# A change to a kernel

A Trainium2 kernel in raw Bass. Each change is traced through the code before it is run; then its result is given, and at the end why.

## The inputs

From the reference program:

~~~python
D_MODEL = 1024
BATCH = 1
SEQ = 512
DEPTH = 2
HEAD_DIM = 64
GROUP_HEADS = 4
GROUP_WIDTH = GROUP_HEADS * HEAD_DIM
N_GROUPS = 4
MIX_WIDTH = N_GROUPS * GROUP_WIDTH
BLOCK = 128
NEG_INF = -1e30
FOX_H = GROUP_HEADS
FOX_BIAS_INIT = 3.0
MLA_H = GROUP_HEADS
MLA_Q_RANK = D_MODEL // 4
MLA_KV_RANK = D_MODEL // 8
MLA_NOPE = HEAD_DIM
MLA_ROPE = HEAD_DIM // 2
MLA_V = HEAD_DIM
ROPE_THETA = 10000.0
SB_H = GROUP_HEADS
SWA_H = GROUP_HEADS
SWA_KV_H = 2
WINDOW = 128
D_FF = ((8 * D_MODEL + 767) // 768) * 256
ALPHA = (2.0 * DEPTH) ** 0.25
BETA = (8.0 * DEPTH) ** -0.25
SPLIT_SIZES = (
    FOX_H * HEAD_DIM, FOX_H * HEAD_DIM, FOX_H * HEAD_DIM, FOX_H,
    MLA_Q_RANK, MLA_KV_RANK, MLA_ROPE,
    SB_H * HEAD_DIM, SB_H * HEAD_DIM, SB_H * HEAD_DIM,
    SWA_H * HEAD_DIM, SWA_KV_H * HEAD_DIM, SWA_KV_H * HEAD_DIM,
)
IN_WIDTH = sum(SPLIT_SIZES)
MIX_WIDTH_2 = D_MODEL
DA_WIDTH = MIX_WIDTH_2 // 2
SC_WIDTH = MIX_WIDTH_2 // 4
DA_HEAD_DIM = 64
Q_BLOCK = 128
def setup_inputs(seed=0):
    out = dict(first_inputs(seed))
    for name, value in second_inputs(seed + 1).items():
        if name != "x":
            out[name + "_2"] = value
    return out
def setup_inputs(seed=0):
    import zlib
    import numpy as np
    out = dict(_drawn_inputs(seed))
    spreads = {}
    factors = {'fox_b_f': 26.392,
     'mla_g_q': 8.0,
     'mla_g_kv': 4.183,
     'swa_sinks': 3.68,
     'mix_g': 2.832,
     'ffn1_norm_2': 4.28,
     'lam_k1_2': 5.857,
     'lam_k2_2': 8.0,
     'subln_gain_2': 20.45,
     'lru_conv_b_2': 13.626,
     'lru_ba_2': 170.939,
     'lru_bx_2': 64.0,
     'ffn2_norm_2': 6.345,
     'final_norm_2': 21.102,
     'mix_norm_2': 3.077,
     'lru_wa_2': 3.109}
    for name, (base, spread) in spreads.items():
        noise = np.random.default_rng([zlib.crc32(name.encode()), seed]).standard_normal(out[name].shape)
        drawn = base * np.exp(spread * noise) if base else spread * noise
        out[name] = __import__('jax').numpy.asarray(drawn.astype(out[name].dtype))
    for name, factor in factors.items():
        out[name] = (out[name] * factor).astype(out[name].dtype)
    return out
~~~

## The kernel

This version passes the check below. Parts that the changes do not touch are left out, as marked.

~~~python
from contextlib import ExitStack, contextmanager
import math
import numpy as np
import concourse.bass as bass
from concourse import mybir
F32 = mybir.dt.float32
F32R = mybir.dt.float32r
ALU = mybir.AluOpType
ACT = mybir.ActivationFunctionType
AX = mybir.AxisListType
P = 128
D = 1024
S = 512
DEPTH = 2
HD = 64
DC = D // P
TT = S // P
FF = 2816
FC = FF // P
# ... lines 20 to 23 left out
SLOTS = 4
UNIT = 8 * P
# ... lines 26 to 33 left out
C2 = dict(ffn1=0, mix=8, ffn2=16, sc_w=24, lru_w=30, lru_b=38, ba=40, bx=42, lam=44, subln=46,
          final=47, lq1=55, lk1=56, lq2=57, lk2=58)
# ... lines 36 to 40 left out
LN_HALVED = dict(ln1=DC - 2, ln2=DC - 1)
LN_SOURCE = dict(ln1=("wo",), ln2=("ffn", "down"))
def ln_parts(tag):
    first = LN_HALVED[tag]
# ... lines 45 to 52 left out
GROUP_ITEMS = 2 * TT
# ... lines 54 to 59 stand in the diff
    item = item_at(n)
# ... lines 61 to 63 left out
def turned_at(i):
    return i * (i + 1) // 2
def group_at(n, behind):
    g, at = divmod(n - GROUP_ITEMS - behind, GROUP_ITEMS)
# ... lines 68 to 71 left out
        lo, hi = max(m * T5W, bank * S), min((m + 1) * T5W, (bank + 1) * S)
# ... lines 73 to 101 left out
        for key in mine:
# ... lines 103 to 106 left out
    def done(self, key, n=1):
        assert key not in self.events, (self.name, key)
# ... lines 109 to 113 left out
    def number(self, key, rounds=None):
# ... lines 115 to 117 left out
        value, loops = known[self.name][key]
# ... lines 119 to 122 left out
    def after(self, key, rounds=None):
        return self.sem, self.number(key, rounds)
# ... lines 125 to 130 left out
        (start, _), (later, loops) = known[self.name][first], known[self.name][again]
        name, _, i = self.counts.loops[-1]
# ... lines 133 to 135 left out
    def slot(self, key, depth):
        if not self.counts.known:
            return 0
        value, loops = self.counts.known[self.name][key]
        assert all(each % depth == 0 for each, _ in loops.values()), (self.name, key, loops)
        return (value - self.credit - 1) % depth
def build(nc, t, known):
    counts = Counts(known)
    loop = counts.loop
    with ExitStack() as ctx:
        def sb(name, shape, dt=F32):
            return ctx.enter_context(nc.sbuf_tensor(name, shape, dt))
        def overlay(*entries):
            with ExitStack() as scope:
                return [scope.enter_context(nc.sbuf_tensor(*entry)) for entry in entries]
        counts.signals = []
        def signal(name, credit=0):
            s = Signal(counts, ctx.enter_context(nc.semaphore(name)), name, credit)
            counts.signals.append(s)
            return s
        resid = sb("resid", [P, DC, S])
# ... lines 157 to 159 left out
        ident = sb("ident", [P, P])
# ... lines 161 to 163 left out
        ones = sb("ones", [P, P])
        zero = sb("zero", [P, 2])
        par1 = sb("par1", [P, N1])
        par2 = sb("par2", [P, N2 + 2])
        small = sb("small", [P, 128])
        cum = sb("cum", [4, S])
        sb("to_line", [P, 8])
        scale_by, diag = overlay(("scale_by", [P, S], F32), ("diag", [P, 4 * TT, P], F32))
        aug_k, aug_q = overlay(("aug_k", [P, S], F32R), ("aug_q", [P, 4, S], F32R))
        ln_shift, ln_sum, ln_squares, ln_square = overlay(
# ... lines 174 to 183 stand in the diff
         lat_hi, lat_lo) = overlay(
# ... lines 185 to 189 left out
        _, probs, probs_t = overlay(("kept_through_attention", [P, 30, S], F32), ("probs", [P, 8, S], F32),
# ... lines 191 to 205 stand in the diff
            ("bucket_r", [P, T5W], F32R), ("t5_row", [P, 8, T5W], F32))
# ... lines 207 to 209 left out
        bank_s = [ctx.enter_context(nc.psum_tensor(f"bank_s{i}", [P, S], F32)) for i in range(4)]
        stat_bank = bank_s[3]
# ... lines 212 to 216 left out
        rel_in = signal("rel_in")
        x_in = [signal(f"x_in{c}") for c in range(DC)]
        par_in = signal("par_in")
        par2_in = signal("par2_in")
        t5_out = signal("t5_out")
        out_done = signal("out_done")
        fills = signal("fills")
        hi_split = signal("hi_split")
        w_split = signal("w_split", SLOTS)
        w_used = signal("w_used", SLOTS)
        sums = signal("sums")
        scores_ready = signal("scores_ready")
        turned = signal("turned")
        a_read = signal("a_read", 2)
        s_read = signal("s_read", 4)
        x_hi = signal("x_hi")
        squared = signal("squared")
        rooted = signal("rooted")
# ... lines 235 to 237 left out
        v_read = signal("v_read", 2)
        x_lo = signal("x_lo")
        value = signal("value")
        centered = signal("centered")
        scaled = signal("scaled")
        diag_ready = signal("diag_ready")
# ... lines 244 to 247 left out
        dve_step = signal("dve_step")
# ... lines 249 to 271 left out
                    pool.wait_ge(w_used.sem, w_split.before(("unit", u))[1])
                    pool.tensor_tensor(zero[:, 1:2], zero[:, 0:1], zero[:, 0:1], ALU.add)
                    pool.tensor_copy(w_hi[:, u, :], raw[:, u, :]).then_inc(*hi_split.done(("unit", u)))
# ... lines 275 to 278 left out
        def _(pe):
            def a_bank(key):
                pe.wait_ge(*a_read.before(key))
                return bank_a[a_read.slot(key, 2)]
            def v_bank(key):
                pe.wait_ge(*v_read.before(key))
                return bank_v[v_read.slot(key, 2)]
# ... lines 286 to 288 left out
            def unit(key):
                pe.wait_ge(w_split.sem, w_used.number(key))
                return w_used.slot(key, SLOTS)
            def mm3(out, lhs_hi, lhs_lo, rhs_hi, rhs_lo, first, last):
                pe.matmul(out, lhs_hi, rhs_hi, start=first, stop=False)
                pe.matmul(out, lhs_hi, rhs_lo, start=False, stop=False)
                return pe.matmul(out, lhs_lo, rhs_hi, start=False, stop=last)
            def w_tile(u, k, n=P):
                return w_hi[:, u, k * n:(k + 1) * n], w_lo[:, u, k * n:(k + 1) * n]
# ... lines 298 to 305 left out
            def is_split(tag):
                return lambda c: x_lo.after((tag, c))
# ... lines 308 to 321 left out
            def token_sums(key, source, n=0, bank=stat_bank):
                for tile in range(TT):
                    mm = pe.matmul(bank[:, n + tile:n + tile + 1], source[:, tile * P:(tile + 1) * P],
                                   ones[:, 0:1], start=True, stop=True, skip_group_check=True)
                mm.then_inc(*sums.done(key))
            def spread(tag, groups=1, diagonal=diag):
                for g in range(groups):
                    pe.wait_ge(*diag_ready.after((tag, g)))
                    pe.matmul(bank_s[g][:, :], ones[:, :], diagonal[:, g * TT:(g + 1) * TT, :], start=True, stop=True
                              ).then_inc(*sums.done((tag, "spread", g)))
# ... lines 332 to 334 left out
            def early_sums(tag, ready, source):
                pe.wait_ge(*ready)
                token_sums((tag, "sum"), source, 0, a_bank(tag))
# ... lines 338 to 425 left out
            def turn(key, source, n):
                pe.wait_ge(*probs_ready.after(key))
                b = a_bank(key)
# ... lines 429 to 453 stand in the diff
# ... lines 454 to 456 left out
                for h in PAIRS[tag][p]:
                    pe.wait_ge(*a_read.after((tag, h, TT - 1)))
# ... lines 459 to 546 left out
            def attention():
                scores = dict(fox=fox_scores, mla=mla_scores, stick=stick_scores, swa=swa_scores)
                for n in range(len(STREAM) + TURN_LAG + 1):
# ... lines 550 to 558 left out
                    if item_at(m):
                        tag, p, i = item_at(m)
                        for k, h in enumerate(PAIRS[tag][p]):
# ... lines 562 to 571 stand in the diff
                    n, cut = (i + 1) * P, slice(i * P, (i + 1) * P)
                    lo = max(i - 1, 0) * P
                    banks = s_banks([("diff", h, i, m) for m in range(2)])
                    for m, b in enumerate(banks):
                        pe.matmul(b[:, 0:n], mix2[half(m), h, cut], da_k[half(m), h, 0:n], start=True, stop=True)
                    for m, b in enumerate(banks):
                        pe.matmul(b[:, lo:n], ident_r[:, :], t5_hi[:, 2 * h + m, 256 - (n - lo):256],
                                  start=False, stop=True, skip_group_check=True)
# ... lines 580 to 589 stand in the diff
            pe.wait_ge(*dve_step.after("rel_lo"))
# ... lines 591 to 644 left out
            with loop(pe, "layer2", DEPTH):
# ... lines 646 to 653 left out
                for n in range(2):
# ... lines 655 to 690 stand in the diff
        @block.scalar
        def _(act):
            def a_bank(key):
                return bank_a[a_read.slot(key, 2)]
            def split_hi(tag, c, source, dest=xn_hi):
                act.activation(dest[:, c, :], source, ACT.Copy).then_inc(*x_hi.done((tag, c)))
            def split_hi_half(tag, c, s, source):
                act.activation(xn_hi[:, c, HALVES[s]], source, ACT.Copy).then_inc(*x_hi.done((tag, c, s)))
            def square(key, source, out):
                act.activation(out, source, ACT.Square).then_inc(*squared.done(key))
            def root(tag, groups):
                act.wait_ge(*dve_step.after((tag, "var")))
                act.activation(small[:, 16:16 + groups * TT], small[:, 0:groups * TT], ACT.Sqrt
                               ).then_inc(*rooted.done(tag))
            def copy_bank(key, ready, out, rows=slice(0, P), n=S, func=ACT.Copy, **kw):
                act.wait_ge(*ready.after(key))
                act.activation(out, a_bank(key)[rows, 0:n], func, **kw).then_inc(*a_read.done(key))
            def apply_norm(tag, groups, per, dest):
                for c in range(groups * per):
                    last = c % per == per - 1
                    act.wait_ge(*(scaled if last else value).after((tag, c)))
                    split_hi(tag, c, work[:, c % 4, :], dest)
# ... lines 713 to 716 left out
            def keep_sums(key, g):
                act.wait_ge(*sums.after((key, "sum")))
                act.activation(small[:, g * TT:(g + 1) * TT], a_bank(key)[:, 0:TT], ACT.Copy).then_inc(*a_read.done(key))
# ... lines 720 to 785 left out
            def exp_item(key, slot, n, item):
                act.wait_ge(*row_max.after(key))
# ... lines 788 to 802 stand in the diff
                tag, p, i = item_at(m)
                lo, n = first_block(tag, i), i + 1 - first_block(tag, i)
# ... lines 805 to 918 left out
            act.wait_ge(*par2_in.after("first"))
            act.wait_ge(*x_lo.after(("ln2", DC - 1, 1)))
            gained("first", C2["ffn1"], lambda c: None)
            with loop(act, "layer2", DEPTH) as l:
                ffn_scaled("ffn1", "rms1")
                gained("rms2", C2["mix"], lambda c: act.wait_ge(*v_read.after(("ffn1", "down", c))))
                root("rms2", 1)
                act.dma_start(lru_w[:, :, :], t["lru_w"][l]).then_inc(*par_in.done("lru_w", 16))
                t5 = da_v[:, :, :].rearrange("p t c -> p (t c)").rearrange("p (m k) -> p m k", k=256)
                act.dma_start(t5, t["t5_skewed"]).then_inc(*par_in.done("tables2", 16))
                for n in range(2):
                    copy_bank(("lg", n), w_used, lru_g[:, n, :])
                for n in range(2):
                    copy_bank(("scc", n), w_used, sc_c[:, n, :])
# ... lines 933 to 940 stand in the diff
                act.activation(small[:, 96:98], lam, ACT.Abs).then_inc(*act_step.done("lam_abs"))
                act.wait_ge(*act_step.after("lam_abs"))
# ... lines 943 to 950 stand in the diff
                                  bias=par2[:, C2[column] + c:C2[column] + c + 1])
                act.wait_ge(*a_read.after(("gate", "i", 1)))
                act.wait_ge(*dve_step.after("s8"))
                for c in range(2):
                    act.activation(lru_a[:, c, :], gate_r[:, c, :], ACT.Exp, scale=small[:, 104 + c:105 + c]
                                   ).then_inc(*act_step.done(("lru_a", c)))
                    act.activation(gate_r[:, c, :], gate_r[:, c, :], ACT.Tanh, scale=small[:, 102 + c:103 + c]
                                   ).then_inc(*act_step.done(("tanh", c)))
                for c in range(2):
                    act.wait_ge(*dve_step.after(("mult2", c)))
                    act.activation(gate_r[:, c, :], gate_r[:, c, :], ACT.Sqrt).then_inc(*act_step.done(("mult", c)))
# ... lines 962 to 988 stand in the diff
                ffn_scaled("ffn2", "rms3")
                act.wait_ge(*par2_in.after("next"))
                gained("next", C2["ffn1"], lambda c: act.wait_ge(*v_read.after(("ffn2", "down", c))))
            root("final", 1)
        @block.vector
        def _(dve):
            def v_bank(key):
                return bank_v[v_read.slot(key, 2)]
            def step(ins, key):
                ins.then_inc(*dve_step.done(key))
                dve.wait_ge(*dve_step.after(key))
            def split_lo(tag, c, source, hi=xn_hi, lo=xn_lo):
                dve.wait_ge(*x_hi.after((tag, c)))
                dve.tensor_tensor(lo[:, c, :], source, hi[:, c, :].bitcast(F32), ALU.subtract
                                  ).then_inc(*x_lo.done((tag, c)))
# ... lines 1004 to 1014 left out
            def inverse_root(tag, groups, n, eps, source=stat_bank):
                dve.tensor_scalar(small[:, 0:groups * TT], source[:, 0:groups * TT], 1.0 / n, eps,
                                  ALU.mult, ALU.add).then_inc(*dve_step.done((tag, "var")))
                inverse(tag, groups)
# ... lines 1019 to 1058 left out
            def times_factor(out, signalled, ready, source=None):
                dve.wait_ge(*ready)
                dve.tensor_tensor(out, out if source is None else source, scale_by[:, :], ALU.mult).then_inc(*signalled)
# ... lines 1062 to 1123 left out
                dve.tensor_tensor(work[:, 3, :], resid[:, 0, :], resid[:, 1, :], ALU.add).then_inc(*added.done((tag, "first")))
# ... lines 1125 to 1363 left out
            with loop(dve, "layer2", DEPTH):
# ... lines 1365 to 1376 left out
                for c in range(2):
# ... lines 1378 to 1380 left out
                    for d in (1, 2, 3):
                        ins = dve.scalar_tensor_tensor(out=xr[:, c, d:S], in0=lru_x[:, c, 0:S - d], scalar=w(3 - d),
                                                       in1=xr[:, c, d:S], op0=ALU.mult, op1=ALU.add)
                        step(ins, ("lconv", c, d) if d < 3 else ("xr", c))
                for n in range(2):
                    key = ("scx", n)
                    times_factor(sc_c[:, n, :], dve_step.done(("scc", n)), a_read.after(("scc", n)))
                    times_factor(sc_x[:, n, :], v_read.done(key), w_used.after(key), v_bank(key)[:, :])
# ... lines 1389 to 1404 stand in the diff
                dve.wait_ge(*act_step.after("lam_exp"))
# ... lines 1406 to 1420 left out
                dve.tensor_scalar(small[:, 126:127], small[:, 68:69], par2[:, N2:N2 + 1], None, ALU.subtract
# ... lines 1422 to 1432 stand in the diff
                    step(dve.tensor_scalar(lru_x[:, c, :], gate_r[:, c, :], 1.0, None, ALU.add), ("t1", c))
# ... lines 1434 to 1439 stand in the diff
                    step(dve.tensor_tensor(xr[:, c, :], xr[:, c, :], gate_r[:, c, :], ALU.mult), ("b", c))
# ... lines 1441 to 1443 left out
                    dve.tensor_tensor(mix2[:, 6 + c, :], lru_x[:, c, :], lru_g[:, c, :], ALU.mult
                                      ).then_inc(*dve_step.done(("mix2", 6 + c)))
                for tile in (1, 3):
# ... lines 1447 to 1453 stand in the diff
                            key, k = ("diff", h, i, m), 32 + 2 * (n % 8) + m
# ... lines 1455 to 1457 left out
                    if 1 <= n <= len(heads):
                        h, i = heads[n - 1]
                        w, k, slot = (i + 1) * P, 2 * ((n - 1) % 8), (n - 1) % 4 * 2
                        dve.wait_ge(*s_read.after(("diff", h, i, 1)))
# ... lines 1462 to 1465 left out
                                               None, ALU.mult), ("p0", h, i))
# ... lines 1467 to 1485 stand in the diff
                dve.wait_ge(*par2_in.after("next"))
                down("ffn2", lambda c: gained_lo("next", C2["ffn1"], c))
            factor("final")
            for c in range(DC):
                dve.scalar_tensor_tensor(out=resid[:, c, :], in0=resid[:, c, :], scalar=col(par2, C2, "final", c),
                                         in1=scale_by[:, :], op0=ALU.mult, op1=ALU.mult).then_inc(*scaled.done(("final", c)))
# ... lines 1492 to 1494 left out
def _proj_units(w):
    return [_cols_unit(w[:, c:c + P]) for c in range(0, w.shape[1], P)]
def _row_units(w):
    per = UNIT // w.shape[1]
    return [w[n * per * P:(n + 1) * per * P].reshape(per, P, -1).transpose(1, 0, 2).reshape(P, UNIT)
            for n in range(DC // per)]
# ... lines 1501 to 1508 left out
def _units(a):
# ... lines 1510 to 1516 left out
        first = np.zeros((D, P), np.float32)
# ... lines 1518 to 1536 left out
        out += _proj_units(wo) + _ffn_units(a["w_gate"][l], a["w_up"][l], a["w_down"][l])
# ... lines 1538 to 1546 stand in the diff
    return np.stack(out).reshape(UNITS // SLOTS, SLOTS, P, UNIT)
def _parameters(a):
    pairs = [0, 2, 1, 3]
    par1 = np.zeros((DEPTH, P, N1), np.float32)
    par2 = np.zeros((DEPTH + 1, P, N2 + 2), np.float32)
    lru_w = np.zeros((DEPTH, P, 4, P), np.float32)
# ... lines 1553 to 1582 left out
    par2[DEPTH] = par2[DEPTH - 1]
    return par1, par2, lru_w
def _tables():
    at = np.arange(P)
# ... lines 1587 to 1605 left out
    return dict(ident=np.eye(P, dtype=f32), mask=causal, strict=strict,
                bucket_of=bucket_of, rope=np.ascontiguousarray(rope), alibi=np.ascontiguousarray(alibi))
def arrays(inputs):
    a = {k: np.asarray(v) for k, v in inputs.items()}
    par1, par2, lru_w = _parameters(a)
# ... lines 1611 to 1613 left out
def program(nc, ins):
    t = {name: nc.dram_tensor(f"in_{name}", a.shape, F32, kind="ExternalInput").ap() for name, a in ins.items()}
    t["out"] = nc.dram_tensor("out_0", (P, DC, S), F32, kind="ExternalOutput").ap()
    rows = nc.dram_tensor("t5_rows", (8, P, T5W), F32, kind="Internal")
# ... lines 1618 to 1623 left out
    ins = arrays(inputs)
# ... lines 1625 to 1633 left out
~~~

## The check

Each version is built for the chip and then run in the instruction-level simulator with its race detector on. The run must end, and the outputs must be finite and agree with the reference within bounds. A version can fail by a data race, a semaphore race, a deadlock, NaN or inf, wrong values, a read of memory that it has not written, or a refusal by the build. The simulator fills memory that was never written with NaN and refuses most reads of bytes that still belong to an earlier tile.

## Change 1, to the kernel above

~~~diff
--- before.py
+++ after.py
@@ -54,6 +54,22 @@
 FILLERS = (("sq", 0), ("sq", 1), ("sk", 0), ("sk", 1), ("sv", 0), ("sv", 1), ("sv", 2), ("sv", 3),
            ("wq", 0), ("wq", 1), "wk")
 OUT_CHUNK = dict(fox=0, mla=2, stick=4, swa=6)
+DIFF_ITEMS = [(h, i) for h in range(4) for i in range(TT)]
+DIFF_LAG = 2
+DIFF_FILLERS = ((("k2", 1), 0, 2), (("q2", 2), 2, 4), (("k2", 2), 4, 6), (("q2", 3), 6, 8), (("k2", 3), 8, 10),
+                (("scb", 0), 10, 13), (("scb", 1), 13, 16))
+OPEN_ENDS = 3
+EARLY_CHUNKS = ((6, 7), (4, 5))
+def diff_filler_chunks(n):
+    for key, begin, end in DIFF_FILLERS:
+        if begin <= n < end:
+            at = [DC * k // (end - begin) for k in range(end - begin + 1)]
+            return key, range(at[n - begin], at[n - begin + 1])
+    return None, ()
+def diff_filler_ended(n):
+    return next((key for key, _, end in DIFF_FILLERS if end == n), None)
+def head_ending_at(n):
+    return DIFF_ITEMS[n][0] if 0 <= n < len(DIFF_ITEMS) and DIFF_ITEMS[n][1] == TT - 1 else None
 def item_at(n):
     return STREAM[n] if 0 <= n < len(STREAM) else None
 def pair_ending_at(n):
@@ -174,10 +190,10 @@
             ("ln_shift", [P, S], F32), ("ln_sum", [P, S], F32), ("ln_squares", [P, S], F32),
             ("ln_square", [P, 2, S], F32))
         tails, = overlay(("tails", [P, 4, S], F32))
+        _, t5_lo = overlay(("factor_kept", [P, S], F32), ("t5_lo", [P, 8, 256], F32R))
         sb("place_of_factors", [P, 5 * S])
         work = sb("work", [P, 4, S])
         xn_hi, xn_lo = overlay(("xn_hi", [P, DC, S], F32R), ("xn_lo", [P, DC, S], F32R))
-        probs2_t, probs2 = overlay(("probs2_t", [P, 2, TT, S], F32), ("probs2", [P, 8, S], F32))
         sb("place_of_xn", [P, 2 * DC * S])
         h_hi, h_lo = overlay(("h_hi", [P, FC, S], F32R), ("h_lo", [P, FC, S], F32R))
         (qmix, fox_k, fox_v, sb_k, sw_v, swa_k, mla_q, mla_k, mla_v, alibi, cq, rope,
@@ -191,15 +207,19 @@
                                     ("probs_t", [P, 2, turned_at(TT), P], F32))
         lat_diag = qmix[:, 4:6, :].rearrange("p c (t k) -> p (c t) k", k=P)
         group_squares = fox_k
-        (mix2, da_k, da_v, sc_c, sc_x, sc_b, lru_x, lru_g, xr, gate_r, gate_i, lru_a, lru_w, t5_hi, t5_lo) = overlay(
-            ("mix2", [P, DC, S], F32), ("da_k", [P, 4, S], F32), ("da_v", [P, TT, S], F32),
-            ("sc_c", [P, 2, S], F32), ("sc_x", [P, 2, S], F32), ("sc_b", [P, 2, S], F32),
-            ("lru_x", [P, 2, S], F32), ("lru_g", [P, 2, S], F32), ("xr", [P, 2, S], F32),
-            ("gate_r", [P, 2, S], F32), ("gate_i", [P, 2, S], F32), ("lru_a", [P, 2, S], F32),
-            ("lru_w", [P, 4, P], F32), ("t5_hi", [P, 8, 256], F32R),
-            ("t5_lo", [P, 8, 256], F32R))
-        _, mix_hi, mix_lo = overlay(("mix2_again", [P, DC, S], F32), ("mix_hi", [P, DC, S], F32R),
-                                    ("mix_lo", [P, DC, S], F32R))
+        mix2, mix_hi, mix_lo_place, probs2, probs2_t, t5_hi, gate_i = overlay(
+            ("mix2", [P, DC, S], F32), ("mix_hi", [P, DC, S], F32R), ("mix_lo", [P, DC, S], F32R),
+            ("probs2", [P, 8, S], F32), ("probs2_t", [P, 2, turned_at(TT), P], F32), ("t5_hi", [P, 8, 256], F32R),
+            ("gate_i", [P, 2, S], F32))
+        _, da_k, _, da_v, _, sc_c, sc_x, lru_x, lru_g, xr, gate_r, _, _, mix_lo_heads = overlay(
+            ("mix2_again", [P, DC, S], F32), ("da_k", [P, 4, S], F32), ("mix_hi_late", [P, 4, S], F32),
+            ("da_v", [P, TT, S], F32), ("mix_lo_late", [P, 4, S], F32), ("sc_c", [P, 2, S], F32),
+            ("sc_x", [P, 2, S], F32), ("lru_x", [P, 2, S], F32), ("lru_g", [P, 2, S], F32), ("xr", [P, 2, S], F32),
+            ("gate_r", [P, 2, S], F32), ("gap", [P, S], F32), ("t5_hi_again", [P, 8, 256], F32),
+            ("mix_lo_heads", [P, 3, S], F32R))
+        lru_a, lru_w = work[:, 0:2, :], work[:, 2, :].rearrange("p (m k) -> p m k", k=P)
+        def mix_lo_of(c):
+            return mix_lo_heads[:, c, :] if c < 3 else mix_lo_place[:, c, :]
         bucket_of, rel, rel_far, rel_rows, rel_hi, rel_lo, bucket_r, t5_row = overlay(
             ("bucket_of", [P, T5W], F32), ("rel", [P, 8], F32), ("rel_far", [P, 8], F32),
             ("rel_rows", [P, 8, P], F32), ("rel_hi", [P, 8, P], F32R), ("rel_lo", [P, 8, P], F32R),
@@ -429,25 +449,7 @@
                 for j in range(n):
                     mm = pe.transpose(b[:, j * P:(j + 1) * P], source[:, j * P:(j + 1) * P], ident[:, :])
                 mm.then_inc(*turned.done(key))
-            def attend(items, scores, turn_item, finish, extra=None):
-                lag = 3
-                for n in range(len(items) + lag + 1):
-                    if n < len(items):
-                        scores(items[n])
-                    if lag <= n < len(items) + lag:
-                        turn_item(n - lag)
-                    if n > lag and items[n - lag - 1][1] == TT - 1:
-                        finish(items[n - lag - 1][0])
-                    if extra:
-                        extra(n)
-            heads = [(h, i) for h in range(4) for i in range(TT)]
-            def values(tag, h, v, pt):
-                pe.wait_ge(*a_read.after((tag, h, TT - 1)))
-                b = v_bank((tag, "out", h))
-                for j in range(TT):
-                    mm = pe.matmul(b[:, j * P:S], v(j, h), pt[:, h % 2, j, j * P:S],
-                                   start=(j == 0), stop=True, skip_group_check=True)
-                mm.then_inc(*sums.done((tag, "out", h)))
+            heads = DIFF_ITEMS
             def half(n):
                 return slice(n * HD, (n + 1) * HD)
             def pair_values(tag, p):
@@ -562,10 +564,6 @@
                             turn((tag, h, i), probs[:, (2 * m + k) % 8, :], i + 1 - first_block(tag, i))
                     if group_at(n, 5):
                         early_sums(group_at(n, 5), added.after((group_at(n, 5), "squares")), group_squares[:, 0, :])
-            def head_sums(n):
-                h = n // 4 - 2
-                if n % 4 == 1 and h in (0, 1):
-                    early_sums(("subln", h), squared.after(("subln", h)), work[:, h, :])
             def diff():
                 def scores(item):
                     h, i = item
@@ -580,10 +578,84 @@
                         pe.matmul(b[:, lo:n], ident_r[:, :], t5_lo[:, 2 * h + m, 256 - (n - lo):256],
                                   start=False, stop=True, skip_group_check=True
                                   ).then_inc(*scores_ready.done(("diff", h, i, m)))
-                attend(heads, scores,
-                       lambda n: turn(("diff", *heads[n]), probs2[:, n % 4 * 2, :], heads[n][1] + 1),
-                       lambda h: values("diff", h, lambda j, h: da_v[:, j, h * P:(h + 1) * P], probs2_t),
-                       lambda n: head_sums(n))
+                def head_values(h):
+                    pe.wait_ge(*a_read.after(("diff", h, TT - 1)))
+                    b = v_bank(("diff", "out", h))
+                    for i in range(TT):
+                        for j in range(i + 1):
+                            mm = pe.matmul(b[:, i * P:(i + 1) * P], da_v[:, j, h * P:(h + 1) * P],
+                                           probs2_t[:, h % 2, turned_at(i) + j, :], start=(j == 0), stop=(j == i),
+                                           skip_group_check=True)
+                    mm.then_inc(*sums.done(("diff", "out", h)))
+                def filler(n):
+                    key, chunks = diff_filler_chunks(n)
+                    if key is None:
+                        return
+                    if 0 in chunks:
+                        filler_bank[key] = v_bank(key)
+                    u = unit(key) if 0 in chunks else w_used.slot(key, SLOTS)
+                    for c in chunks:
+                        mm = mm3(filler_bank[key][:, :], *w_tile(u, c), xn_hi[:, c, :], xn_lo[:, c, :], c == 0, c == DC - 1)
+                    if DC - 1 in chunks:
+                        mm.then_inc(*w_used.done(key))
+                banks = {}
+                def end_chunks(c, ks):
+                    u = w_used.slot(("wout", c), SLOTS)
+                    for k in ks:
+                        if c == 0:
+                            pe.wait_ge(*x_lo.after(("subln", k)))
+                        mm = mm3(banks[c][:, :], *w_tile(u, k), mix_hi[:, k, :], mix_lo_of(k), k == EARLY_CHUNKS[0][0], k == 3)
+                    return mm
+                def open_end(c):
+                    unit(("wout", c))
+                    banks[c] = stat_bank if c == 2 else v_bank(("wout", c))
+                def head_row(h):
+                    pe.wait_ge(*diag_ready.after(("headrow", h)))
+                    if h == 3:
+                        pe.wait_ge(*value.after(("subln", 0)))
+                    pe.matmul(bank_s[h % 3][:, :], ones[:, :], diag[:, h * TT:(h + 1) * TT, :], start=True, stop=True
+                              ).then_inc(*sums.done(("headrow", h)))
+                ready = {0: a_read.after(("v2", 2)), 1: v_read.after(("k2", 1)), 2: v_read.after(("k2", 2)),
+                         3: v_read.after(("k2", 3))}
+                for n in range(len(heads) + DIFF_LAG + 1):
+                    if n < len(heads):
+                        h, i = heads[n]
+                        if i == 0:
+                            pe.wait_ge(*ready[h])
+                        scores(heads[n])
+                    if head_ending_at(n - DIFF_LAG - 1) is not None:
+                        head_values(head_ending_at(n - DIFF_LAG - 1))
+                    filler(n)
+                    if DIFF_LAG <= n < len(heads) + DIFF_LAG:
+                        m = n - DIFF_LAG
+                        turn(("diff", *heads[m]), probs2[:, m % 4 * 2, :], heads[m][1] + 1)
+                    h = n // 4 - 2
+                    if n % 4 == 0 and h >= 0:
+                        early_sums(("subln", h), squared.after(("subln", h)), work[:, h, :])
+                    if n == len(heads):
+                        open_end(0)
+                    if n in (len(heads), len(heads) + 1):
+                        end_chunks(0, EARLY_CHUNKS[n - len(heads)])
+                for h in range(3):
+                    if h == 0:
+                        pe.wait_ge(*s_read.after(("diff", 3, TT - 1, 1)))
+                    head_row(h)
+                open_end(1)
+                end_chunks(1, EARLY_CHUNKS[0] + EARLY_CHUNKS[1])
+                early_sums(("subln", 3), squared.after(("subln", 3)), work[:, 3, :])
+                end_chunks(0, range(3))
+                end_chunks(1, range(3))
+                head_row(3)
+                open_end(2)
+                end_chunks(2, EARLY_CHUNKS[0] + EARLY_CHUNKS[1] + (0, 1, 2))
+                for c in range(OPEN_ENDS):
+                    end_chunks(c, (3,)).then_inc(*w_used.done(("wout", c)))
+                for c in range(OPEN_ENDS, DC):
+                    u = unit(("wout", c))
+                    b = v_bank(("wout", c))
+                    for k in range(DC):
+                        mm = mm3(b[:, :], *w_tile(u, k), mix_hi[:, k, :], mix_lo_of(k), k == 0, k == DC - 1)
+                    mm.then_inc(*w_used.done(("wout", c)))
             pe.sem_inc(w_used.sem, SLOTS)
             pe.wait_ge(*fills.after("ones"))
             pe.wait_ge(*rel_in.after("bucket_of"))
@@ -655,36 +727,28 @@
                     project(("scc", n), a_bank)
                 for n in range(2):
                     project(("scx", n), v_bank)
-                for n in range(2):
-                    project(("scb", n), a_bank)
+                for c in range(2):
+                    pe.wait_ge(*par_in.after("lru_w"))
+                    pe.wait_ge(*dve_step.after(("xr", c)))
+                    for m, name in enumerate("ri"):
+                        b = a_bank(("gate", name, c))
+                        pe.matmul(b[:, :], lru_w[:, 2 * m + c, :], xr[:, c, :], start=True, stop=True
+                                  ).then_inc(*sums.done(("gate", name, c)))
                 pe.wait_ge(*dve_step.after("lam_products"))
                 pe.matmul(stat_bank[:, 0:2], ones[0:HD, :], small[0:HD, 64:66], start=True, stop=True
                           ).then_inc(*sums.done("lam_sums"))
-                for n in range(4):
-                    project(("q2", n), a_bank)
-                pe.wait_ge(*par_in.after("tables2"))
-                for n in range(4):
-                    if n % 2 == 0:
-                        c = n // 2
-                        pe.wait_ge(*dve_step.after(("xr", c)))
-                        for m, name in enumerate("ri"):
-                            b = a_bank(("gate", name, c))
-                            pe.matmul(b[:, :], lru_w[:, 2 * m + c, :], xr[:, c, :], start=True, stop=True
-                                      ).then_inc(*sums.done(("gate", name, c)))
-                    project(("k2", n), v_bank)
+                project(("q2", 0), v_bank)
+                project(("k2", 0), v_bank)
                 project_rows("v2", 4, S)
                 for n in range(2):
                     unit(("pad", n))
                     pe.matmul(stat_bank[:, 2:4], ones[:, :], ones[:, 0:2], start=True, stop=True
                               ).then_inc(*w_used.done(("pad", n)))
-                pe.wait_ge(*dve_step.after(("q2", 3)))
+                project(("q2", 1), v_bank)
+                pe.wait_ge(*v_read.after(("k2", 0)))
+                pe.wait_ge(*v_read.after(("v2", 3)))
+                pe.wait_ge(*dve_step.after("t5_lo"))
                 diff()
-                for h in (2, 3):
-                    pe.wait_ge(*squared.after(("subln", h)))
-                    token_sums((("subln", h), "sum"), work[:, h, :], h * TT)
-                spread("subln", 4)
-                for c in range(DC):
-                    project(("wout", c), v_bank, is_split("subln") if c == 0 else None, mix_hi, mix_lo)
                 ffn("ffn2", is_split("rms3"), ("rms3", None))
             square_sums("final", added.after(("next", DC - 1)))
             spread("final")
@@ -788,15 +852,14 @@
                 b = bank_s[s_read.slot(key, 4)]
                 act.activation(slot[:, 0:n], b[:, 0:n], ACT.Exp, bias=small[:, 32 + item:33 + item],
                                accum_out=small[:, 64 + item:65 + item]).then_inc(*s_read.done(key))
-            def keep_turned(tag, n, pt, blocks):
-                h, i = heads[n]
-                key = (tag, h, i)
+            def keep_turned(n):
+                h, i = DIFF_ITEMS[n]
+                key = ("diff", h, i)
                 if i == 0 and h >= 2:
-                    act.wait_ge(*sums.after((tag, "out", h - 2)))
+                    act.wait_ge(*sums.after(("diff", "out", h - 2)))
                 act.wait_ge(*turned.after(key))
-                lo = i + 1 - blocks
-                act.activation(pt[:, h % 2, lo:i + 1, i * P:(i + 1) * P],
-                               a_bank(key)[:, 0:blocks * P].rearrange("p (j q) -> p j q", q=P), ACT.Copy
+                act.activation(probs2_t[:, h % 2, turned_at(i):turned_at(i) + i + 1, :],
+                               a_bank(key)[:, 0:(i + 1) * P].rearrange("p (j q) -> p j q", q=P), ACT.Copy
                                ).then_inc(*a_read.done(key))
             heads = [(h, i) for h in range(4) for i in range(TT)]
             def keep_pair(m):
@@ -933,8 +996,6 @@
                 for n in range(2):
                     act.wait_ge(*value.after(("lg", n)))
                     act.activation(lru_g[:, n, :], lru_g[:, n, :], ACT.Gelu_apprx_tanh).then_inc(*act_step.done(("gelu", n)))
-                for n in range(2):
-                    copy_bank(("scb", n), w_used, sc_b[:, n, :])
                 act.wait_ge(*par_in.after("tables2"))
                 act.activation(t5_hi[:, :, :], t5, ACT.Copy).then_inc(*act_step.done("t5_hi"))
                 lam = par2[:, C2["lam"]:C2["lam"] + 2]
@@ -943,8 +1004,6 @@
                 act.activation(small[:, 98:100], small[:, 96:98], ACT.Exp, scale=-1.0).then_inc(*act_step.done("lam_exp"))
                 act.wait_ge(*sums.after("lam_sums"))
                 act.activation(small[:, 66:68], stat_bank[:, 0:2], ACT.Exp).then_inc(*act_step.done("lam_sums"))
-                for n in range(4):
-                    copy_bank(("q2", n), w_used, mix2[:, n, :])
                 for c in range(2):
                     for name, dest, column in (("r", gate_r, "ba"), ("i", gate_i, "bx")):
                         copy_bank(("gate", name, c), sums, dest[:, c, :], func=ACT.Sigmoid,
@@ -962,27 +1021,44 @@
                 act.wait_ge(*dve_step.after("t5_lo"))
                 for tile in (0, 2):
                     copy_bank(("v2", tile), sums, da_v[:, tile, :], scale=small[:, tile:tile + 1])
-                for n in range(len(heads) + 3):
+                def subln_square(h):
+                    act.wait_ge(*v_read.after(("diff", "out", h)))
+                    square(("subln", h), mix2[:, h, :], work[:, h, :])
+                def head_root(first, n):
+                    cols = slice(first * TT, (first + n) * TT)
+                    act.wait_ge(*dve_step.after(("headvar", first)))
+                    act.activation(small[:, 16 + cols.start:16 + cols.stop], small[:, cols], ACT.Sqrt
+                                   ).then_inc(*rooted.done(("head", first)))
+                def head_hi(h):
+                    act.wait_ge(*value.after(("subln", h)))
+                    split_hi("subln", h, work[:, h, :], mix_hi)
+                for n in range(len(heads) + DIFF_LAG):
                     if n < len(heads):
                         h, i = heads[n]
                         for m in range(2):
                             exp_item(("diff", h, i, m), probs2[:, n % 4 * 2 + m, :], (i + 1) * P, 2 * (n % 8) + m)
-                    if n >= 3:
-                        keep_turned("diff", n - 3, probs2_t, heads[n - 3][1] + 1)
+                    if n >= DIFF_LAG:
+                        keep_turned(n - DIFF_LAG)
+                    if n in (2, 3):
+                        act.wait_ge(*dve_step.after(("mix2", n + 4)))
+                        split_hi("subln", n + 4, mix2[:, n + 4, :], mix_hi)
+                    if n in (14, 17):
+                        c = {14: 4, 17: 5}[n]
+                        act.wait_ge(*v_read.after(("scb", c - 4)))
+                        split_hi("subln", c, mix2[:, c, :], mix_hi)
+                    if head_ending_at(n - DIFF_LAG - 2) is not None:
+                        subln_square(head_ending_at(n - DIFF_LAG - 2))
                     h = n // 4 - 2
-                    if h in (0, 1) and n % 4 == 0:
-                        act.wait_ge(*v_read.after(("diff", "out", h)))
-                        square(("subln", h), mix2[:, h, :], work[:, h, :])
-                    if h in (0, 1) and n % 4 == 1:
+                    if n % 4 == 0 and h >= 0:
                         keep_sums(("subln", h), h)
-                for h in (2, 3):
-                    act.wait_ge(*v_read.after(("diff", "out", h)))
-                    square(("subln", h), mix2[:, h, :], work[:, h, :])
-                root("subln", 4)
-                apply_norm("subln", 4, 1, mix_hi)
-                for c in range(4, DC):
-                    act.wait_ge(*dve_step.after(("mix2", c)))
-                    split_hi("subln", c, mix2[:, c, :], mix_hi)
+                    if n == len(heads):
+                        head_root(0, 3)
+                subln_square(3)
+                for h in range(3):
+                    head_hi(h)
+                keep_sums(("subln", 3), 3)
+                head_root(3, 1)
+                head_hi(3)
                 gained("rms3", C2["ffn2"], lambda c: act.wait_ge(*v_read.after(("wout", c))))
                 act.wait_ge(*x_lo.after(("rms3", DC - 1)))
                 act.dma_start(par2[:, :], t["par2"][l + 1]).then_inc(*par2_in.done("next", 16))
@@ -1389,16 +1465,6 @@
                     dve.wait_ge(*dve_step.after(("scc", n)))
                     dve.wait_ge(*v_read.after(key))
                     step(dve.tensor_tensor(sc_x[:, n, :], sc_c[:, n, :], sc_x[:, n, :], ALU.mult), ("sc", n))
-                for c in range(2):
-                    w = lambda k: par2[:, C2["sc_w"] + 2 * k + c:C2["sc_w"] + 2 * k + c + 1]
-                    step(dve.tensor_scalar(sc_c[:, c, :], sc_x[:, c, :], w(2), None, ALU.mult), ("conv", c, 0))
-                    for d in (1, 2):
-                        step(dve.scalar_tensor_tensor(out=sc_c[:, c, d:S], in0=sc_x[:, c, 0:S - d], scalar=w(2 - d),
-                                                      in1=sc_c[:, c, d:S], op0=ALU.mult, op1=ALU.add), ("conv", c, d))
-                    times_factor(sc_b[:, c, :], dve_step.done(("scb", c)), a_read.after(("scb", c)))
-                    dve.wait_ge(*dve_step.after(("scb", c)))
-                    dve.tensor_tensor(mix2[:, 4 + c, :], sc_c[:, c, :], sc_b[:, c, :], ALU.mult
-                                      ).then_inc(*dve_step.done(("mix2", 4 + c)))
                 dve.wait_ge(*act_step.after("t5_hi"))
                 t5 = da_v[:, :, :].rearrange("p t c -> p (t c)").rearrange("p (m k) -> p m k", k=256)
                 dve.tensor_tensor(t5_lo[:, :, :], t5, t5_hi[:, :, :].bitcast(F32), ALU.subtract).then_inc(*dve_step.done("t5_lo"))
@@ -1422,11 +1488,11 @@
                                   ).then_inc(*dve_step.done("neg_lam"))
                 step(dve.tensor_scalar(small[:, 127:128], col(par2, C2, "subln"), par2[:, N2 + 1:N2 + 2], None, ALU.mult),
                      "subln")
-                for n in range(4):
-                    dve.wait_ge(*a_read.after(("q2", n)))
-                    dve.scalar_tensor_tensor(out=mix2[:, n, :], in0=mix2[:, n, :], scalar=HD ** -0.5, in1=scale_by[:, :],
-                                             op0=ALU.mult, op1=ALU.mult).then_inc(*dve_step.done(("q2", n)))
-                for n in range(4):
+                def keep_q(n):
+                    dve.wait_ge(*w_used.after(("q2", n)))
+                    dve.scalar_tensor_tensor(out=mix2[:, n, :], in0=v_bank(("q2", n))[:, :], scalar=HD ** -0.5,
+                                             in1=scale_by[:, :], op0=ALU.mult, op1=ALU.mult).then_inc(*v_read.done(("q2", n)))
+                def keep_k(n):
                     times_factor(da_k[:, n, :], v_read.done(("k2", n)), w_used.after(("k2", n)), v_bank(("k2", n))[:, :])
                 for c in range(2):
                     dve.wait_ge(*act_step.after(("tanh", c)))
@@ -1434,6 +1500,8 @@
                     step(dve.reciprocal(lru_x[:, c, :], lru_x[:, c, :]), ("t2", c))
                     step(dve.scalar_tensor_tensor(out=gate_r[:, c, :], in0=gate_r[:, c, :], scalar=2.0,
                                                   in1=lru_x[:, c, :], op0=ALU.mult, op1=ALU.mult), ("mult2", c))
+                keep_q(0)
+                keep_k(0)
                 for c in range(2):
                     step(dve.tensor_tensor(xr[:, c, :], xr[:, c, :], gate_i[:, c, :], ALU.mult), ("ix", c))
                     dve.wait_ge(*act_step.after(("mult", c)))
@@ -1447,7 +1515,52 @@
                     dve.wait_ge(*(sums.after(("v2", 1)) if tile == 1 else w_used.after(("v2", "unit", 3))))
                     dve.tensor_scalar(da_v[:, tile, :], v_bank(("v2", tile))[:, :], small[:, tile:tile + 1], None, ALU.mult
                                       ).then_inc(*v_read.done(("v2", tile)))
-                for n in range(len(heads) + 5):
+                def short_conv(c):
+                    w = lambda k: par2[:, C2["sc_w"] + 2 * k + c:C2["sc_w"] + 2 * k + c + 1]
+                    step(dve.tensor_scalar(sc_c[:, c, :], sc_x[:, c, :], w(2), None, ALU.mult), ("conv", c, 0))
+                    for d in (1, 2):
+                        step(dve.scalar_tensor_tensor(out=sc_c[:, c, d:S], in0=sc_x[:, c, 0:S - d], scalar=w(2 - d),
+                                                      in1=sc_c[:, c, d:S], op0=ALU.mult, op1=ALU.add), ("conv", c, d))
+                    step(dve.tensor_tensor(mix2[:, 4 + c, :], sc_c[:, c, :], scale_by[:, :], ALU.mult), ("conv", c))
+                def keep_diff_filler(key):
+                    name, n = key
+                    if name == "q2":
+                        keep_q(n)
+                    elif name == "k2":
+                        keep_k(n)
+                    else:
+                        dve.wait_ge(*w_used.after(key))
+                        dve.tensor_tensor(mix2[:, 4 + n, :], v_bank(key)[:, :], mix2[:, 4 + n, :], ALU.mult
+                                          ).then_inc(*v_read.done(key))
+                def late_lo(c):
+                    dve.wait_ge(*x_hi.after(("subln", c)))
+                    dve.tensor_tensor(mix_lo_of(c), mix2[:, c, :], mix_hi[:, c, :].bitcast(F32), ALU.subtract
+                                      ).then_inc(*x_lo.done(("subln", c)))
+                def head_variance(first, n):
+                    cols = slice(first * TT, (first + n) * TT)
+                    dve.wait_ge(*a_read.after(("subln", first + n - 1)))
+                    dve.tensor_scalar(small[:, cols], small[:, cols], 1.0 / P, 1e-5, ALU.mult, ALU.add
+                                      ).then_inc(*dve_step.done(("headvar", first)))
+                def head_diagonals(first, n):
+                    cols = slice(first * TT, (first + n) * TT)
+                    dve.wait_ge(*rooted.after(("head", first)))
+                    step(dve.reciprocal(small[:, cols], small[:, 16 + cols.start:16 + cols.stop]), ("headrstd", first))
+                    for h in range(first, first + n):
+                        for j in range(h * TT, (h + 1) * TT):
+                            ins = dve.tensor_scalar(diag[:, j, :], ident[:, :], small[:, j:j + 1], None, ALU.mult)
+                        ins.then_inc(*diag_ready.done(("headrow", h)))
+                def head_apply(h):
+                    dve.wait_ge(*sums.after(("headrow", h)))
+                    dve.scalar_tensor_tensor(out=work[:, h, :], in0=mix2[:, h, :], scalar=small[:, 127:128],
+                                             in1=bank_s[h % 3][:, :], op0=ALU.mult, op1=ALU.mult).then_inc(*value.done(("subln", h)))
+                def head_lo(h):
+                    dve.wait_ge(*x_hi.after(("subln", h)))
+                    dve.tensor_tensor(mix_lo_of(h), work[:, h, :], mix_hi[:, h, :].bitcast(F32), ALU.subtract
+                                      ).then_inc(*x_lo.done(("subln", h)))
+                keep_q(1)
+                for n in range(len(heads) + DIFF_LAG + 2):
+                    if diff_filler_ended(n):
+                        keep_diff_filler(diff_filler_ended(n))
                     if n < len(heads):
                         h, i = heads[n]
                         for m in range(2):
@@ -1467,19 +1580,32 @@
                         dve.scalar_tensor_tensor(out=probs2[:, slot, 0:w], in0=probs2[:, slot + 1, 0:w],
                                                  scalar=small[:, 97 + k:98 + k], in1=probs2[:, slot, 0:w],
                                                  op0=ALU.mult, op1=ALU.add).then_inc(*probs_ready.done(("diff", h, i)))
-                    if n >= 5 and heads[n - 5][1] == TT - 1:
-                        h = heads[n - 5][0]
+                    h = head_ending_at(n - DIFF_LAG - 2)
+                    if h is not None:
                         keep(("diff", "out", h), sums, mix2[:, h, :])
-                dve.wait_ge(*a_read.after(("subln", 1)))
-                dve.wait_ge(*sums.after((("subln", 3), "sum")))
-                step(dve.tensor_copy(small[:, 2 * TT:4 * TT], stat_bank[:, 2 * TT:4 * TT]), ("subln", "sums"))
-                inverse_root("subln", 4, P, 1e-5, small)
-                apply_norm("subln", 4, 1, lambda c: mix2[:, c, :], lambda c: small[:, 127:128], mix_hi, mix_lo)
-                for c in range(4, DC):
-                    split_lo("subln", c, mix2[:, c, :], mix_hi, mix_lo)
+                    if n in (3, 5):
+                        short_conv((n - 3) // 2)
+                    if n in (4, 6):
+                        late_lo(6 + (n - 4) // 2)
+                    if n == 15:
+                        late_lo(4)
+                    if n == len(heads):
+                        head_variance(0, 3)
+                    if n == len(heads) + 1:
+                        head_diagonals(0, 3)
+                        late_lo(5)
+                for h in range(3):
+                    head_apply(h)
+                for h in range(3):
+                    head_lo(h)
+                head_variance(3, 1)
+                head_diagonals(3, 1)
+                head_apply(3)
+                head_lo(3)
                 for c in range(DC):
                     dve.wait_ge(*w_used.after(("wout", c)))
-                    dve.tensor_tensor(resid[:, c, :], resid[:, c, :], v_bank(("wout", c))[:, :], ALU.add
+                    b = stat_bank if c == 2 else v_bank(("wout", c))
+                    dve.tensor_tensor(resid[:, c, :], resid[:, c, :], b[:, :], ALU.add
                                       ).then_inc(*v_read.done(("wout", c)))
                     gained_lo("rms3", C2["ffn2"], c)
                 ffn_scaled("ffn2", "rms3")
@@ -1538,9 +1664,11 @@
     for l in range(DEPTH):
         q, k, v, b, c, x, lx, lg = np.split(a["w_in_2"][l], [512, 1024, 1536, 1792, 2048, 2304, 2560], axis=1)
         out += _ffn_units(a["ffn1_gate_2"][l], a["ffn1_up_2"][l], a["ffn1_down_2"][l])
-        for w in (lg, lx, c, x, b, q, k):
+        for w in (lg, lx, c, x):
             out += _proj_units(w)
-        out += _row_units(v) + [np.zeros((P, UNIT), np.float32)] * 2
+        q, k = _proj_units(q), _proj_units(k)
+        out += [q[0], k[0]] + _row_units(v) + [np.zeros((P, UNIT), np.float32)] * 2
+        out += [q[1], k[1], q[2], k[2], q[3], k[3]] + _proj_units(b)
         out += _proj_units(a["w_out_2"][l])
         out += _ffn_units(a["ffn2_gate_2"][l], a["ffn2_up_2"][l], a["ffn2_down_2"][l])
     assert len(out) == UNITS
~~~

### Trace

1. Inventory, in diff order.
 - Constants: `DIFF_ITEMS`, `DIFF_LAG = 2`, filler table with ranges 0-2, 2-4, 4-6, 6-8, 8-10, 10-13, 13-16.
 - Factor region: `t5_lo` moves behind `factor_kept`. The `probs2`/`probs2_t` overlay over the xn place is removed.
 - Mix region: two new overlays. `lru_a`, `lru_w` move into `work`; `mix_lo_of(c)` is new.
 - PE: `attend`, `values`, `head_sums` go. `head_values`, `filler`, `open_end`, `end_chunks` and `head_row` come, with wout 2 accumulating in `stat_bank`.
 - PE projections: q2 on `bank_v`, scb later, gates earlier.
 - ACT: `keep_turned` packs triangularly; early `split_hi` of chunks 6, 7, 4, 5; per-head roots.
 - DVE: `short_conv` moves into the attention loop; `keep_q`, `keep_k`, `late_lo` and per-head norms are new.
 - Host: unit order of q, k, v, pads and b.

2. Factor region, in units of S floats (2048 bytes). `scale_by` is 0-1 and `diag` is 16*128 floats, 1-5. `factor_kept` is 0-1 and `t5_lo` is 8*256 floats, 1-5. Does a diagonal overwrite `t5_lo` before its last reader? The last `t5_lo` matmul belongs to item 15. DVE at n=16 waits `s_read.after(("diff", h, i, 1))` for item 15, and `head_diagonals(0, 3)` runs at n=17. That wait closes it.

3. Mix region, first overlay: mix2 0-8, mix_hi 8-16, mix_lo_place 16-24, probs2 24-32, probs2_t 2*10*128 floats = 5 units 32-37, t5_hi 37-41, gate_i 41-43. Second overlay, same base since nothing is reserved between: mix2_again 0-8, da_k 8-12, mix_hi_late 12-16, da_v 16-20, mix_lo_late 20-24, sc_c 24-26, sc_x 26-28, lru_x 28-30, lru_g 30-32, xr 32-34, gate_r 34-36, gap 36-37, t5_hi_again 37-41, mix_lo_heads 41-44. The extent of 44 equals `h_hi` plus `h_lo`, 2*22 units, so space holds.

4. Consequence: probs2 slots 0 and 1 are `sc_c[:, 0]` and `sc_c[:, 1]`; slots 2 and 3 are `sc_x[:, 0]` and `sc_x[:, 1]`; slots 4-7 are lru_x and lru_g. Which of these still live when `diff` starts? The lru results are consumed into mix2 6 and 7 before the DVE loop. `sc_x` is not: its reader `short_conv` is called inside the loop, at `if n in (3, 5)`.

5. Trace of the slots. ACT writes `probs2[:, n % 4 * 2 + m, :]`, width (i+1)*128.
 - Item 0: slots 0, 1, width 128.
 - Item 1: slots 2, 3, width 256. This replaces columns 0-255 of both `sc_x` chunks.
 - Item 2: slots 4, 5, width 384. Item 3: slots 6, 7, width 512.
 DVE at n=2 waits `s_read` for item 1 and then forms its probabilities in slot 2. At n=3, `short_conv(0)` reads `sc_x[:, 0, :]`, slot 2, whose first 256 columns are attention probabilities. No copy of `sc_x` is made elsewhere. Those values are wrong with certainty, and they flow into `mix2[:, 4]`.

6. Is the overlap also unordered anywhere? Trip n=3: ACT may be at item 3, slots 6 and 7. Item 4 needs the row maximum that DVE gives at n=4. So `short_conv(0)` on slots 0 and 2 is ordered against ACT. PE reads slot 0 in the turn of item 0 at its n=2, before the scores of item 3. Matmuls complete in program order, as the Trainium skill's TensorE page states, and DVE has the scores of item 3 by then. No race here, only wrong data.

7. Trip n=5: DVE first issues the row maxima of item 5, then finishes item 4, then runs `short_conv(1)`. ACT's `exp_item` for item 5 has one wait, `act.wait_ge(*row_max.after(key))`, and writes `slot[:, 0:n]` with slots 2 and 3, since 5 % 4 * 2 = 2. `short_conv(1)` reads `sc_x[:, 1, :]`, which is slot 3, three times (d = 0, 1, 2). DVE waits for item 5's `s_read` only at n=6, and nothing makes ACT wait for the `("conv", 1, ...)` steps. The ACT write of slot 3, columns 0-255, and the DVE read of the same bytes are on different engines with no semaphore between them. That is a data race.

8. Can a hidden row maximum line reverse this? The row maximum code stands in `if n < len(heads)` ahead of the item n-1 part, and the `if n in (3, 5)` call follows both. Its increments precede `short_conv` on the DVE queue, so they cannot cover it.

9. Other aliases. `mix_lo_heads` 0 and 1 lie on gate_i, dead before the loop; chunk 2 lies at 43-44, unused. `mix_lo_of(3)` is unit 19, the fourth da_v tile: `head_lo(3)` follows the head-3 sum that `keep` waited for. `mix_hi[:, 0:3]` lies on da_k heads 0-2: `head_hi` follows `value`, hence all scores. Clean.

10. V banks. DVE's `v_read` order near the end is scb0 (n=13), out2 (15), scb1 (16), out3 (19), wout0. PE opens wout0 at n=16 needing scb1, and out3 at n=18 needing out2. Both are already released without later PE work. wout2 takes a number but uses `stat_bank`; wout3 waits for wout1, whose accumulation closes before. No deadlock.

11. Unit order: lg, lx, c, x, q0, k0, v, two pads, q1, k1, q2, k2, q3, k3, b, wout. PE consumes in that order, scb last before wout. Triangular packing: tile i starts at 0, 1, 3, 6, written `turned_at(i)` to `turned_at(i)+i` and read as `turned_at(i) + j`. It agrees.

12. Weighing. The `sc_x` overlay is the fault. It gives certain wrong values in mix2 chunk 4, and an unordered ACT write against a DVE read in slot 3 at trip 5. The forecast is a data race on the bytes shared by `probs2` and `sc_x`, with wrong values as the fallback.

Verdict before the run: it fails with a data race (chance of passing: 3 in 100).

### Result

The version failed with a semaphore race.

~~~text
SemaphoreRace: PE (I-12482) waits for semaphore $114 par_in >= 112, which can be met by Activation (I-8547) (incremented it to 112) and also by Activation (I-8548) (incremented it to 128): on hardware the wait may pass after either.
~~~

## Trying a fix

PE waits for `par_in` at 112, the number of `lru_w`. Activation issues the `lru_w` DMA (I-8547, to 112) and then the `tables2` DMA (I-8548, to 128) with no wait between them, so increments of the second can meet PE's wait before the weights land. The change's `par_in.after("lru_w")` set it off; the old wait was for `tables2`. Waiting for 128 counts both DMAs. Two further faults stand behind it. Four gates share two A banks: gate r, 1 needs Activation's read of gate r, 0, which stands behind `lam_sums`, now issued by PE after all gates, a cycle. The lambda sum must come first again. And steps 4, 5 and 7 found `sc_x` under `probs2`; both `short_conv` calls must precede the first exponential.

~~~diff
--- before.py
+++ after.py
@@ -728,6 +728,9 @@
                 for n in range(2):
                     project(("scx", n), v_bank)
+                pe.wait_ge(*dve_step.after("lam_products"))
+                pe.matmul(stat_bank[:, 0:2], ones[0:HD, :], small[0:HD, 64:66], start=True, stop=True
+                          ).then_inc(*sums.done("lam_sums"))
+                pe.wait_ge(*par_in.after("tables2"))
                 for c in range(2):
-                    pe.wait_ge(*par_in.after("lru_w"))
                     pe.wait_ge(*dve_step.after(("xr", c)))
                     for m, name in enumerate("ri"):
@@ -735,7 +738,4 @@
                         pe.matmul(b[:, :], lru_w[:, 2 * m + c, :], xr[:, c, :], start=True, stop=True
                                   ).then_inc(*sums.done(("gate", name, c)))
-                pe.wait_ge(*dve_step.after("lam_products"))
-                pe.matmul(stat_bank[:, 0:2], ones[0:HD, :], small[0:HD, 64:66], start=True, stop=True
-                          ).then_inc(*sums.done("lam_sums"))
                 project(("q2", 0), v_bank)
                 project(("k2", 0), v_bank)
@@ -1558,4 +1558,6 @@
                     dve.tensor_tensor(mix_lo_of(h), work[:, h, :], mix_hi[:, h, :].bitcast(F32), ALU.subtract
                                       ).then_inc(*x_lo.done(("subln", h)))
+                for c in range(2):
+                    short_conv(c)
                 keep_q(1)
                 for n in range(len(heads) + DIFF_LAG + 2):
@@ -1584,6 +1586,4 @@
                     if h is not None:
                         keep(("diff", "out", h), sums, mix2[:, h, :])
-                    if n in (3, 5):
-                        short_conv((n - 3) // 2)
                     if n in (4, 6):
                         late_lo(6 + (n - 4) // 2)
~~~

The wait at 128 is met only by both DMAs, and the next layer's increments come after PE's gates. The lambda sum regains its old place, which frees Activation to read the gates. The convolutions finish before DVE's first row maximum, so no exponential can overwrite their input. No count changes. The risk is in left-out lines: the place of `lam_products`, and users of `work`, where `lru_w` and `lru_a` now lie. Chance of passing: 72 in 100.

The patched version passed the check.

The run confirms the three edits together, though not on a chip; no run tested one alone, so the bank cycle and the `sc_x` fault are not proven by it. The patch cures the wait, while the gates now also await the `t5` load. It gives up running `short_conv` inside the attention loop.

## Why change 1 failed

A threshold on a shared DMA semaphore proves the transfers that it counts only if every increment that it does not count is ordered after the wait or after the counted increments. The Trainium skill's DMA page gives the hardware reason: each engine posts its own +1, and with two DMAs in flight on one semaphore a wait can pass before the first has fully landed. Before the change, `pe.wait_ge(*par_in.after("tables2"))` stood ahead of the gates and needed every increment of both; `dve_step.after(("xr", c))` orders nothing about the load. A chip could be harmed, since the gate matmul could read stale bytes of `work[:, 2, :]`, where `lru_w` now lives.

The trace in hindsight. No numbered step examined the gate move. Step 1 noted "gates earlier" and dropped it, so the threshold of the new `lru_w` wait was never set beside the two adjacent `dma_start` lines.

Step 10's "No deadlock" came from V banks only and is false: the A banks of the gates and the wait for `lam_sums` close a cycle in the printed lines, though no run reached it.

Steps 5 and 7 named a second fault, `sc_x` under `probs2` slots 2 and 3. It stands up in the code but no run showed it; the patched version runs both convolutions before the attention loop. Step 12 took that race as first met, though the gate wait comes earlier on PE.

To carry over. When a wait on a shared DMA semaphore is moved or its threshold lowered, list the DMAs that can be in flight on that semaphore. Each increment that the threshold does not count must be ordered after the wait or after the counted increments; otherwise use a threshold that counts it too, or a separate semaphore. When matmuls move on PE, recheck the bank releases of the consumer engine against its own order of waits.
